# A change to a kernel

A Trainium2 kernel in Tile for eight cores. Each change is traced through the code before it is run; then its result is given, and at the end why.

## The inputs

From the reference program:

~~~python
D_MODEL = 1024
BATCH = 1
SEQ = 4096
DEPTH = 1
CHUNK = 64
Q_BLOCK = 128
FOX_HEADS = 8
FOX_HEAD_DIM = 64
FOX_WIDTH = FOX_HEADS * FOX_HEAD_DIM
RET_HEADS = 4
RET_HEAD_DIM = 128
RET_WIDTH = RET_HEADS * RET_HEAD_DIM
D_MIX = FOX_WIDTH + RET_WIDTH
SPLIT_SIZES = [FOX_WIDTH, FOX_WIDTH, FOX_WIDTH, FOX_WIDTH, FOX_HEADS, RET_WIDTH, RET_WIDTH, RET_WIDTH, RET_WIDTH]
D_IN = sum(SPLIT_SIZES)
ROPE_BASE = 10000.0
NORM_EPS = 1e-6
GN_EPS = 1e-5
kernel_name = "hybrid_fox_retention_block"
_drawn_inputs = setup_float32
def setup_float32(seed: int = 0) -> dict:
    key = jax.random.key(0)
    kx, kg1, kin, kfb, kout, kg2 = jax.random.split(key, 6)
    x = jax.random.normal(kx, (BATCH, SEQ, D_MODEL), jnp.float32)
    pre_norm_gain = 1.0 + 0.02 * jax.random.normal(kg1, (DEPTH, D_MODEL), jnp.float32)
    w_in = jax.random.normal(kin, (DEPTH, D_MODEL, D_IN), jnp.float32) * (D_MODEL ** -0.5)
    fox_forget_bias = jnp.linspace(1.0, 6.0, FOX_HEADS, dtype=jnp.float32)[None, :] + 0.01 * jax.random.normal(kfb, (DEPTH, FOX_HEADS), jnp.float32)
    w_out = jax.random.normal(kout, (DEPTH, D_MIX, D_MODEL), jnp.float32) * (D_MIX ** -0.5)
    post_norm_gain = 1.0 + 0.02 * jax.random.normal(kg2, (DEPTH, D_MODEL), jnp.float32)
    return {"x": x, "pre_norm_gain": pre_norm_gain, "w_in": w_in, "fox_forget_bias": fox_forget_bias, "w_out": w_out, "post_norm_gain": post_norm_gain}
def setup_float32(seed=0):
    import zlib
    import numpy as np
    out = dict(_drawn_inputs(seed))
    spreads = {}
    factors = {}
    for name, (base, spread) in spreads.items():
        noise = np.random.default_rng([zlib.crc32(name.encode()), seed]).standard_normal(out[name].shape)
        drawn = base * np.exp(spread * noise) if base else spread * noise
        out[name] = __import__('jax').numpy.asarray(drawn.astype(out[name].dtype))
    for name, factor in factors.items():
        out[name] = (out[name] * factor).astype(out[name].dtype)
    return out
def setup_inputs():
    return {k: jnp.asarray(v).astype(jnp.bfloat16) for k, v in setup_float32(0).items()}
~~~

## The kernel

This version passes the check below.

~~~python
import numpy as np
import ml_dtypes
import concourse.bass as bass
import concourse.tile as tile
from concourse import mybir
from concourse.libnrt import (
    PhysicalAddress,
    crosses_d2d,
    get_dma_mask_from_physical,
    logical_to_physical_core_id,
)
from concourse.kernels.custom_comms.mesh import (
    tile_mesh_allgather_device,
    tile_mesh_alltoall_device,
)
BF = mybir.dt.bfloat16
F32 = mybir.dt.float32
ACT = mybir.ActivationFunctionType
ALU = mybir.AluOpType
AX = mybir.AxisListType
GROUPS = [list(range(8))]
NP_BF = ml_dtypes.bfloat16
AXES = ("core_a", "core_b", "hbm")
VW = 68
def input_shard_spec():
    return {"x": (None, AXES, None)}
def _tables():
    lg = np.log1p(-np.exp(np.linspace(np.log(1.0 / 32), np.log(1.0 / 512), 4)))
    inv = 1.0 / (10000.0 ** (np.arange(64) / 64.0))
    ang = np.arange(4096)[:, None] * inv[None, :]
    cos, sin = np.cos(ang), np.sin(ang)
    rope = np.stack([cos, -sin, sin], 1).reshape(8, 4, 128, 3, 64).transpose(0, 2, 1, 3, 4)
    rope = np.ascontiguousarray(rope.reshape(8, 128, 768)).astype(NP_BF)
    i = np.arange(128)
    sc = 128.0 ** -0.5
    dec = np.zeros((128, 4, 4, 128))
    for h in range(4):
        for d in range(4):
            m = np.exp(lg[h] * np.abs(128 * d + i[None, :] - i[:, None]))
            if d == 0:
                m = m * ((i[:, None] // 64) <= (i[None, :] // 64))
            dec[:, h, d, :] = m * sc
    dec = dec.reshape(128, 2048).astype(NP_BF)
    loc = np.arange(512)
    qdec = np.exp(lg[:, None] * (loc[None, :] + 1.0))
    qdec = np.broadcast_to(qdec.reshape(1, 2048), (128, 2048)).astype(NP_BF)
    kdec = np.exp(lg[None, None, :] * (511.0 - (np.arange(4)[None, :, None] * 128 + i[:, None, None]))) * sc
    kdec = kdec.reshape(128, 16).astype(np.float32)
    wst = np.zeros((8, 8, 4))
    for r in range(8):
        for s in range(r):
            wst[r, s] = np.exp(lg * 512.0 * (r - 1 - s))
    wst = np.broadcast_to(wst.reshape(8, 1, 32), (8, 128, 32)).astype(np.float32)
    tri = (i[:, None] <= i[None, :]).astype(NP_BF)
    ident = np.eye(128).astype(NP_BF)
    neg = np.where(i[:, None] > i[None, :], -1e30, 0.0).astype(NP_BF)
    ones = np.ones((128, 128)).astype(NP_BF)
    blk = np.zeros((128, 2))
    blk[:64, 0] = 1
    blk[64:, 1] = 1
    cst = np.concatenate([tri, ident, neg, ones, blk.astype(NP_BF)], axis=1)
    return rope, dec, np.ascontiguousarray(qdec), kdec, np.ascontiguousarray(wst), cst
def kernel(tc, ins, outs):
    nc = tc.nc
    out = outs[0]
    rope_np, dec_np, qdec_np, kdec_np, wst_np, cst_np = _tables()
    rope_d = nc.inline_tensor(rope_np, name="ropetab")
    dec_d = nc.inline_tensor(dec_np, name="dectab")
    qdec_d = nc.inline_tensor(qdec_np, name="qdectab")
    kdec_d = nc.inline_tensor(kdec_np, name="kdectab")
    wst_d = nc.inline_tensor(wst_np, name="wsttab")
    cst_d = nc.inline_tensor(cst_np, name="csttab")
    x = ins["x"][0]
    w_in = ins["w_in"][0].rearrange("(k p) c -> p k c", p=128)
    w_out = ins["w_out"][0].rearrange("(k p) c -> p k c", p=128)
    pid = nc.sync.partition_id()
    from contextlib import ExitStack
    with ExitStack() as es:
        cp = es.enter_context(tc.sbuf_pool(name="const", bufs=1))
        wk = es.enter_context(tc.sbuf_pool(name="work", bufs=2))
        pp = es.enter_context(tc.sbuf_pool(name="pt", bufs=3))
        ps_s = es.enter_context(tc.psum_pool(name="ps_s", bufs=2))
        ps_a = es.enter_context(tc.psum_pool(name="ps_a", bufs=1))
        ps_g = es.enter_context(tc.psum_pool(name="ps_g", bufs=2))
        def T(name, shape, dt=BF, tag="", bufs=None):
            return cp.tile(shape, dt, name=name, tag=tag or name, bufs=bufs)
        xin = T("xin", [128, 4, 1024])
        cst = T("cst", [128, 514])
        g1b = T("g1b", [128, 1024])
        nc.scalar.dma_start(out=cst[:, 0:256], in_=cst_d[:, 0:256])
        for t in range(4):
            nc.sync.dma_start(out=xin[:, t, :], in_=x[t * 128:(t + 1) * 128, :])
        nc.scalar.dma_start(out=g1b[:], in_=ins["pre_norm_gain"][0:1, :].broadcast_to([128, 1024]))
        nc.scalar.dma_start(out=cst[:, 256:514], in_=cst_d[:, 256:514])
        tri, ident, neg, ones = cst[:, 0:128], cst[:, 128:256], cst[:, 256:384], cst[:, 384:512]
        def wload(name, c0, n, eng):
            t = T(name, [128, 8, n], tag="w" if n == 512 else "", bufs=4 if n == 512 else None)
            for k in ((0, 4), (4, 8)) if name == "wfv" else ((0, 8),):
                eng.dma_start(out=t[:, k[0]:k[1]], in_=w_in[:, k[0]:k[1], c0:c0 + n])
            return t
        wfv = wload("wfv", 1024, 512, nc.sync)
        wff = wload("wff", 2048, 8, nc.gpsimd)
        fbb = T("fbb", [128, 8])
        nc.gpsimd.dma_start(out=fbb[:], in_=ins["fox_forget_bias"][0:1, :].broadcast_to([128, 8]))
        wfk = wload("wfk", 512, 512, nc.sync)
        wfq = wload("wfq", 0, 512, nc.sync)
        wrk = wload("wrk", 2568, 512, nc.sync)
        rope = T("rope", [128, 4, 3, 64])
        nc.sync.dma_start(out=rope[:], in_=rope_d[bass.ds(pid, 1)].rearrange("o p (t c d) -> p (o t) c d", t=4, c=3))
        kdec = T("kdec", [128, 4, 4], F32)
        nc.sync.dma_start(out=kdec[:], in_=kdec_d[:, :].rearrange("p (t h) -> p t h", t=4))
        wst = T("wst", [128, 8, 4], F32)
        nc.sync.dma_start(out=wst[:], in_=wst_d[bass.ds(pid, 1)].rearrange("o p (r h) -> p (o r) h", r=8))
        wrv = wload("wrv", 3080, 512, nc.sync)
        wrq = wload("wrq", 2056, 512, nc.sync)
        dec = T("dec", [128, 4, 512])
        nc.sync.dma_start(out=dec[:], in_=dec_d[:, :].rearrange("p (h c) -> p h c", h=4))
        qdec = T("qdec", [128, 4, 512])
        nc.sync.dma_start(out=qdec[:], in_=qdec_d[:, :].rearrange("p (h c) -> p h c", h=4))
        wfz = wload("wfz", 1536, 512, nc.sync)
        wrz = wload("wrz", 3592, 512, nc.sync)
        wo = T("wo", [128, 8, 1024])
        nc.sync.dma_start(out=wo[:], in_=w_out)
        g2b = T("g2b", [128, 1024])
        nc.sync.dma_start(out=g2b[:], in_=ins["post_norm_gain"][0:1, :].broadcast_to([128, 1024]))
        mhalf = T("mhalf", [128, 16], F32)
        nc.vector.memset(mhalf[:], -0.5)
        def rsqrt(o, i, n):
            nc.gpsimd.tensor_tensor(out=o, in0=i, in1=mhalf[:, 0:n], op=ALU.pow)
        ENG = mybir.EngineType
        from collections import deque
        from itertools import chain
        es.enter_context(tc.manual_schedule(engines={ENG.PE, ENG.Activation, ENG.DVE, ENG.Pool}))
        xT = T("xT", [128, 8, 512])
        KT = T("KT", [128, 8, 512])
        QT = T("QT", [128, 8, 512])
        nc.gpsimd.memset(QT[64:128].rearrange("p r c -> p (r c)").bitcast(F32), 0.0)
        v_send = T("v_send", [128, 8, 4, VW], tag="vsz")
        one32 = T("one32", [128, 32], F32)
        nc.vector.memset(one32[:], 1.0)
        pf = ps_a.tile([128, 4, 8], F32, name="acc0")
        warm = T("warm", [128, 1], F32)
        nc.scalar.activation(warm[:], one32[:, 0:1], ACT.Square)
        ring = {"wide": True, "n": 0}
        def gtile(shape, dt=F32):
            ring["n"] += 1
            if ring["wide"] and ring["n"] % 2:
                return ps_s.tile(shape, dt, name="st")
            return ps_g.tile(shape, dt, name="g")
        def proj_mm(p, w, t, ks=range(8)):
            for k in ks:
                nc.tensor.matmul(p[:], lhsT=xT[:, k, t * 128:(t + 1) * 128], rhs=w[:, k, :], start=(k == 0), stop=(k == 7))
        def proj_nat(w, t):
            p = gtile([128, 512], F32)
            proj_mm(p, w, t)
            return p
        def norm_stat(t):
            ssq = wk.tile([128, 1], F32, name="ssq", bufs=4)
            if t != 1:
                sq = wk.tile([128, 1024], BF, name="y")
                nc.scalar.activation(sq[:], xin[:, t, :], ACT.Square, accum_out=ssq[:])
            else:
                sqv = wk.tile([128, 1024], BF, name="y")
                nc.vector.scalar_tensor_tensor(out=sqv[:], in0=xin[:, t, :], scalar=1.0, in1=xin[:, t, :], op0=ALU.mult, op1=ALU.mult, accum_out=ssq[:])
            return ssq
        def norm_rstd(ssq):
            ms = wk.tile([128, 1], F32, name="ms", bufs=4)
            nc.vector.tensor_scalar(ms[:], ssq[:], 1.0 / 1024, 1e-6, op0=ALU.mult, op1=ALU.add)
            rstd = wk.tile([128, 1], F32, name="rstd", bufs=4)
            rsqrt(rstd[:], ms[:], 1)
            return rstd
        def norm_scale(t, rstd):
            xs = wk.tile([128, 1024], BF, name="xs")
            nc.vector.scalar_tensor_tensor(out=xs[:], in0=xin[:, t, :], scalar=rstd[:], in1=g1b[:], op0=ALU.mult, op1=ALU.mult)
            return xs
        def norm_tr(t, xs):
            pt = gtile([128, 8, 128], BF)
            for k in range(8):
                nc.tensor.transpose(pt[:, k, :], xs[:, k * 128:(k + 1) * 128], ident)
            nc.scalar.copy(out=xT[:, :, t * 128:(t + 1) * 128], in_=pt[:])
        def v_tile(t):
            for k in range(8):
                nc.tensor.matmul(pf[:, t, :], lhsT=xT[:, k, t * 128:(t + 1) * 128], rhs=wff[:, k, :], start=(k == 0), stop=(k == 7), skip_group_check=True)
            p = proj_nat(wfv, t)
            nc.vector.tensor_copy(out=v_send[:, :, t, 0:64], in_=p[:].rearrange("p (h d) -> p h d", h=8))
        sqs = [norm_stat(t) for t in (0, 1, 2, 3)]
        rstds = [norm_rstd(q) for q in sqs[:2]]
        xs0 = norm_scale(0, rstds[0])
        xs1 = norm_scale(1, rstds[1])
        rstds += [norm_rstd(q) for q in sqs[2:]]
        norm_tr(0, xs0)
        norm_tr(1, xs1)
        xs2 = norm_scale(2, rstds[2])
        v_tile(0)
        norm_tr(2, xs2)
        xs3 = norm_scale(3, rstds[3])
        norm_tr(3, xs3)
        nc.gpsimd.memset(v_send[:, :, :, 64:VW], 2.0)
        nc.gpsimd.memset(KT[64:128].rearrange("p r c -> p (r c)").bitcast(F32), 0.0)
        nc.gpsimd.memset(KT[64:66, :, :], 1.0)
        for t in range(1, 4):
            v_tile(t)
        fl = T("fl", [128, 4, 8], F32)
        nc.vector.tensor_tensor(out=fl[:], in0=pf[:], in1=fbb[:].unsqueeze(1).broadcast_to([128, 4, 8]), op=ALU.add)
        fa = T("fa", [128, 32], F32)
        flf = fl[:].rearrange("p t h -> p (t h)")
        nc.scalar.activation(fa[:], flf, ACT.Abs)
        fe = T("fe", [128, 32], F32)
        nc.scalar.activation(fe[:], fa[:], ACT.Exp, scale=-1.0)
        fln = T("fln", [128, 32], F32)
        nc.scalar.activation(fln[:], fe[:], ACT.Ln, bias=1.0)
        logf = T("logf", [128, 4, 8], F32)
        nc.vector.scalar_tensor_tensor(out=logf[:].rearrange("p t h -> p (t h)"), in0=flf, scalar=0.0, in1=fln[:], op0=ALU.min, op1=ALU.subtract)
        lf_th = logf[:].rearrange("p t h -> p h t")
        nc.vector.tensor_copy(out=v_send[:, :, :, 65], in_=lf_th)
        nc.vector.tensor_tensor(out=v_send[:, :, :, 66], in0=lf_th, in1=v_send[:, :, :, 65], op=ALU.subtract)
        Vr = T("Vr", [128, 32, VW])
        tile_mesh_alltoall_device(tc, Vr[:].rearrange("p (r t) c -> p r (t c)", r=8), v_send[:].rearrange("p r t c -> p r (t c)"), replica_groups=GROUPS)
        for which, w in ((1, wfk), (0, wfq)):
            qk_send = T(f"qk_send{which}", [64, 8, 512], tag="big", bufs=2)
            for m in range(4):
                p = gtile([128, 512], F32)
                for k in range(8):
                    nc.tensor.matmul(p[:], lhsT=w[:, k, m * 128:(m + 1) * 128], rhs=xT[:, k, :], start=(k == 0), stop=(k == 7))
                sc = 1.0 if which else 0.125
                nc.scalar.activation(qk_send[:, 2 * m, :], p[0:64, :], ACT.Copy, scale=sc)
                nc.vector.tensor_scalar(qk_send[:, 2 * m + 1, :], p[64:128, :], sc, None, op0=ALU.mult)
            tile_mesh_alltoall_device(tc, (KT if which else QT)[0:64], qk_send[:], replica_groups=GROUPS)
        qT = T("qT", [128, 4, 512])
        kT = T("kT", [128, 4, 512])
        kd = T("kd", [128, 4, 512], tag="kdz")
        rv = T("rv", [128, 4, 512])
        def rope_mul(which, t, p):
            pb = wk.tile([128, 4, 2, 64], BF, name="pb", tag="th")
            nc.scalar.copy(out=pb[:].rearrange("p h c d -> p (h c d)"), in_=p[:])
            a = wk.tile([128, 4, 2, 64], BF, name="rota")
            bb = wk.tile([128, 4, 2, 64], BF, name="rotb")
            nc.vector.tensor_tensor(out=a[:].rearrange("p h c d -> p (h c) d"), in0=pb[:].rearrange("p h c d -> p (h c) d"), in1=rope[:, t, 0:1, :].broadcast_to([128, 8, 64]), op=ALU.mult)
            for c in range(2):
                nc.vector.tensor_tensor(out=bb[:, :, c, :], in0=pb[:, :, 1 - c, :], in1=rope[:, t, 1 + c:2 + c, :].broadcast_to([128, 4, 64]), op=ALU.mult)
            rot = wk.tile([128, 512], BF, name="rot")
            nc.vector.tensor_tensor(out=rot[:], in0=a[:].rearrange("p h c d -> p (h c d)"), in1=bb[:].rearrange("p h c d -> p (h c d)"), op=ALU.add)
            if which:
                for h in range(4):
                    nc.vector.tensor_scalar(kd[:, t, h * 128:(h + 1) * 128], rot[:, h * 128:(h + 1) * 128], kdec[:, t, h:h + 1], None, op0=ALU.mult)
            return rot
        def ret_tr(which, t, rot, eng):
            pt = gtile([128, 4, 128], BF)
            for h in range(4):
                nc.tensor.transpose(pt[:, h, :], rot[:, h * 128:(h + 1) * 128], ident)
            dst = (kT if which else qT)[:, :, t * 128:(t + 1) * 128]
            if eng == "act":
                nc.scalar.copy(out=dst, in_=pt[:])
            else:
                nc.vector.tensor_copy(out=dst, in_=pt[:])
        pn = ps_a.tile([128, 3, 32], F32, name="acc0")
        hl = T("hl", [128, 2, 32])
        rows = T("rows", [64, 128])
        negc = T("negc", [128, 32], F32)
        cg = T("cg", [128, 32], F32)
        def c_mm():
            pc = gtile([128, 2, 32], F32)
            for a, m in ((0, tri), (1, ones)):
                for c in (65, 66):
                    nc.tensor.matmul(pc[:, a, :], lhsT=m, rhs=Vr[:, :, c], start=(c == 65), stop=(c == 66), skip_group_check=True)
            cc = T("cc", [128, 2, 32], F32)
            nc.vector.tensor_copy(out=cc[:], in_=pc[:])
            incl = T("incl", [128, 32], F32)
            nc.vector.tensor_tensor_scan(out=incl[:], data0=one32[:], data1=cc[:, 1, :], initial=0.0, op0=ALU.mult, op1=ALU.add)
            nc.vector.tensor_tensor(out=cg[:], in0=incl[:], in1=cc[:, 1, :], op=ALU.subtract)
            nc.vector.tensor_tensor(out=cg[:], in0=cg[:], in1=cc[:, 0, :], op=ALU.add)
            nc.vector.tensor_scalar(negc[:], cg[:], -1.0, None, op0=ALU.mult)
        def qk_prod(r):
            prod = wk.tile([64, 2, 512], BF, name="xs")
            nc.vector.tensor_tensor(out=prod[:], in0=QT[0:64, r:r + 2, :], in1=KT[0:64, r:r + 2, :], op=ALU.mult)
            return prod
        def qk_norm_mm(col, r, prod):
            for i in range(8):
                nc.tensor.matmul(pn[:, col, 4 * r + i:4 * r + i + 1], lhsT=prod[:, i // 4, (i % 4) * 128:(i % 4 + 1) * 128], rhs=ones[0:64, 0:1], start=True, stop=True, skip_group_check=True)
        def r_rows():
            rr = T("rr", [128, 32], F32)
            nc.vector.tensor_tensor(out=rr[:], in0=cg[:], in1=pn[:, 0, :], op=ALU.subtract)
            nc.vector.tensor_copy(out=hl[:, 0, :], in_=rr[:])
            nc.vector.tensor_tensor(out=hl[:, 1, :], in0=rr[:], in1=hl[:, 0, :], op=ALU.subtract)
        def r_put():
            pr = gtile([64, 128], BF)
            nc.tensor.transpose(pr[:], hl[:].rearrange("p a j -> p (a j)"), ident)
            nc.vector.tensor_copy(out=rows[:], in_=pr[:])
            for a in range(2):
                nc.sync.dma_start(
                    out=QT[64 + a:65 + a].rearrange("o r (t i) -> o (r t) i", t=4),
                    in_=rows[32 * a:32 * a + 32, :])
        e_all = T("e_all", [128, 8, 512], tag="w", bufs=4)
        prev = None
        for t in range(4):
            rot = rope_mul(1, t, proj_nat(wrk, t))
            if prev is not None:
                ret_tr(1, t - 1, prev, "dve")
            prev = rot
            p = proj_nat(wrv, t)
            nc.scalar.copy(out=rv[:, t, :], in_=p[:])
        pe = ps_a.tile([128, 4, 128], F32, name="acc1")
        def e_mm():
            for h in range(4):
                for t in range(4):
                    nc.tensor.matmul(pe[:, h, :], lhsT=kd[:, t, h * 128:(h + 1) * 128], rhs=rv[:, t, h * 128:(h + 1) * 128], start=(t == 0), stop=(t == 3), skip_group_check=True)
            e_send = T("e_send", [128, 512])
            nc.scalar.copy(out=e_send[:], in_=pe[:].rearrange("p h d -> p (h d)"))
            tile_mesh_allgather_device(tc, e_all[:], e_send[:], "R p f -> S p R f", replica_groups=GROUPS)
        p = proj_nat(wrq, 0)
        ret_tr(1, 3, prev, "act")
        e_mm()
        rot = rope_mul(0, 0, p)
        c_mm()
        p = proj_nat(wrq, 1)
        ret_tr(0, 0, rot, "act")
        pr0 = qk_prod(0)
        pr2 = qk_prod(2)
        qk_norm_mm(0, 0, pr0)
        qk_norm_mm(0, 2, pr2)
        pr4 = qk_prod(4)
        pr6 = qk_prod(6)
        rot = rope_mul(0, 1, p)
        p = proj_nat(wrq, 2)
        qk_norm_mm(0, 4, pr4)
        qk_norm_mm(0, 6, pr6)
        r_rows()
        ret_tr(0, 1, rot, "act")
        rot = rope_mul(0, 2, p)
        r_put()
        p = proj_nat(wrq, 3)
        ret_tr(0, 2, rot, "act")
        rot3 = rope_mul(0, 3, p)
        o_recvs = [None] * 4
        def units(b):
            us, room = [], [0, 0]
            for j in range(32):
                rj, tj = divmod(j, 4)
                rm = rj if tj <= b else rj + 1
                if rm > 7:
                    continue
                if rm < 4:
                    us.append([(j, rm, 0)])
                    continue
                n = 8 - rm
                bank = next((k for k in range(2) if room[k] >= n), None)
                if bank is None:
                    us.append([])
                    room, bank = [4, 4], 0
                c0 = 4 * bank + 4 - room[bank]
                us[-1].append((j, rm, c0 - rm))
                room[bank] -= n
            return us
        def attention(b):
            acc0 = ps_a.tile([128, 4, 65], F32, name="acc0")
            acc1 = ps_a.tile([128, 4, 65], F32, name="acc1")
            accs = (acc0, acc1)
            pend = []
            def av(unit, P):
                for j, rm, sh in unit:
                    for r in range(rm, 8):
                        c0 = (r + sh) * 128
                        nc.tensor.matmul(accs[r // 4][:, r % 4, :], lhsT=P[:, c0:c0 + 128], rhs=Vr[:, j, 0:65], start=(j == 0 and r % 4 == 0), stop=(j == 4 * r + b), skip_group_check=True)
            def qk(unit):
                st = ps_s.tile([128, 1024], F32, name="st")
                P = pp.tile([128, 1024], BF, name="P")
                for j, rm, sh in unit:
                    rj, tj = divmod(j, 4)
                    lhs = KT[:, rj, tj * 128:(tj + 1) * 128]
                    for hf in range(2):
                        r0, r1 = max(rm, 4 * hf), 4 * hf + 4
                        if r0 >= r1:
                            continue
                        diag = tj == b and r0 <= rj < r1
                        nc.tensor.matmul(st[:, (r0 + sh) * 128:(r1 + sh) * 128], lhsT=lhs, rhs=QT[:, r0:r1, b * 128:(b + 1) * 128], start=True, stop=not diag, skip_group_check=True)
                        if diag:
                            nc.tensor.matmul(st[:, (rj + sh) * 128:(rj + sh + 1) * 128], lhsT=ident, rhs=neg, start=False, stop=True, skip_group_check=True)
                for j, rm, sh in unit:
                    c0, c1 = (rm + sh) * 128, (8 + sh) * 128
                    nc.scalar.activation(P[:, c0:c1], st[:, c0:c1], ACT.Exp, bias=negc[:, j:j + 1])
                return P
            for u in units(b):
                P = qk(u)
                pend.append((u, P))
                if len(pend) > 2:
                    av(*pend.pop(0))
                n = sum(8 - rm for _, rm, _ in u)
                yield n * 102, n * 107 + 60 * len(u)
            for i, a in enumerate(pend):
                yield 600, 1000
                av(*a)
            o_send = wk.tile([128, 8, 64], BF, name="o_send")
            for hf in range(2):
                rec = wk.tile([128, 4], F32, name="rec")
                nc.vector.reciprocal(rec[:], accs[hf][:, :, 64])
                nc.vector.tensor_tensor(out=o_send[:, 4 * hf:4 * hf + 4, :], in0=accs[hf][:, :, 0:64], in1=rec[:].unsqueeze(2).broadcast_to([128, 4, 64]), op=ALU.mult)
            o_recv = T(f"o_recv{b}", [128, 8, 64])
            tile_mesh_alltoall_device(tc, o_recv[:], o_send[:], replica_groups=GROUPS)
            o_recvs[b] = o_recv
        szr = T("szr", [128, 4, 512], tag="kdz")
        szf = T("szf", [128, 4, 512], tag="vsz")
        mixT = T("mixT", [128, 8, 512], tag="w", bufs=4)
        scd = T("scd", [128, 4, 1280], tag="p12")
        soff = (0, 512, 896, 1152)
        qg = T("qg", [128, 4, 512])
        ew = e_all
        def gate(w, g, t):
            p = gtile([128, 512], F32)
            for k in (0, 2, 4):
                proj_mm(p, w, t, range(k, k + 2))
                yield ("mid", 525)
            proj_mm(p, w, t, range(6, 8))
            th = wk.tile([128, 512], BF, name="th", tag="th")
            nc.scalar.activation(th[:], p[:], ACT.Tanh, scale=0.5)
            nc.vector.scalar_tensor_tensor(out=g[:, t, :], in0=th[:], scalar=1.0, in1=p[:], op0=ALU.add, op1=ALU.mult)
            yield 525
        def to_mixT(src, e0, t):
            pt = gtile([128, 4, 128], BF)
            for h in range(4):
                nc.tensor.transpose(pt[:, h, :], src[:, h * 128:(h + 1) * 128], ident)
            nc.vector.tensor_copy(out=mixT[:, e0:e0 + 4, t * 128:(t + 1) * 128], in_=pt[:])
        def ret_out(t, res):
            p = gtile([128, 4, 128], F32)
            for h in range(4):
                for a in range(t + 1):
                    nc.tensor.matmul(p[:, h, :], lhsT=scd[:, h, soff[a] + (t - a) * 128:soff[a] + (t - a + 1) * 128], rhs=rv[:, a, h * 128:(h + 1) * 128], start=(a == 0), stop=False, skip_group_check=True)
                nc.tensor.matmul(p[:, h, :], lhsT=qg[:, h, t * 128:(t + 1) * 128], rhs=ew[:, 0, h * 128:(h + 1) * 128], start=False, stop=True, skip_group_check=True)
                if h < 3:
                    yield ("mid", (t + 2) * 66)
            oret = wk.tile([128, 4, 128], F32, name="oret")
            nc.vector.tensor_copy(out=oret[:], in_=p[:])
            yield (t + 2) * 66
            st6 = wk.tile([128, 4, 6], F32, name="st6")
            mv = wk.tile([128, 4, 2], F32, name="mv")
            for h in range(4):
                nc.vector.bn_stats(st6[:, h, :], oret[:, h, :])
            for h in range(4):
                nc.vector.bn_aggr(mv[:, h, :], st6[:, h, :])
            ve = wk.tile([128, 4], F32, name="ve")
            nc.vector.tensor_scalar(ve[:], mv[:, :, 1], 4.0, 4e-5, op0=ALU.mult, op1=ALU.add)
            rs = wk.tile([128, 4], F32, name="rs")
            rsqrt(rs[:], ve[:], 4)
            yield ("lag", 2500)
            on = wk.tile([128, 512], BF, name="on")
            for h in range(4):
                nc.vector.tensor_scalar(on[:, h * 128:(h + 1) * 128], oret[:, h, :], mv[:, h, 0:1], rs[:, h:h + 1], op0=ALU.subtract, op1=ALU.mult)
            mr = wk.tile([128, 512], BF, name="mr")
            nc.vector.tensor_tensor(out=mr[:], in0=on[:], in1=szr[:, t, :], op=ALU.mult)
            res.append(mr)
            yield 0
        ov = out[0].rearrange("(r t p) d -> t p r d", r=8, t=4)
        def gather_y(t, y, s):
            w = s.stop - s.start
            y_all = T("y_all", [128, 7, w], tag="big", bufs=2)
            with tc.collective(replica_groups=GROUPS, shared_outs=[y_all[:]], sems=2, alternate_barrier_sems=True) as cc:
                for arm in tc.SwitchCoreId([ENG.Pool, ENG.SP], n=128):
                    rank = arm.logical % 8
                    base = arm.logical - rank
                    phys = [logical_to_physical_core_id(base + r, arm.node_id_4) for r in range(8)]
                    adr = [PhysicalAddress.from_phys(p, node_id=arm.node_id_4) for p in phys]
                    mask = [get_dma_mask_from_physical(p, phys[0]) for p in phys]
                    far = [int(crosses_d2d(a.pnc, adr[0].pnc)) for a in adr]
                    if rank == 0:
                        nc.sync.dma_start(out=ov[t][:, 0, s], in_=y[:, s])
                        cc.wait_entry_barrier(synchronizes=[y_all[:]])
                        for grp in range(2):
                            cores = [r for r in range(1, 8) if far[r] == grp]
                            if not cores:
                                continue
                            runs = []
                            for r in cores:
                                if runs and runs[-1][1] == r:
                                    runs[-1][1] = r + 1
                                else:
                                    runs.append([r, r + 1])
                            cc.wait_inc(cc.sems[grp], sum(bin(mask[r]).count("1") for r in cores), acquire=[y_all[:, a - 1:e - 1] for a, e in runs])
                            for a, e in runs:
                                nc.sync.dma_start(out=ov[t][:, a:e, s], in_=y_all[:, a - 1:e - 1])
                    else:
                        cc.remote_dma(y_all[:, rank - 1, :], y[:, s], remote_sem=cc.sems[far[rank]], pid=adr[0].pnc, routing_id=adr[0].rid, dma_engine_mask=mask[rank])
        def out_tile(t):
            last = t == 3
            mf = wk.tile([128, 512], BF, name="mf", bufs=1)
            p0 = [gtile([128, 512], F32) for _ in range(2)] if last else None
            def half(p, n, es):
                for e in es:
                    nc.tensor.matmul(p[:], lhsT=mixT[:, e, t * 128:(t + 1) * 128], rhs=wo[:, e, n * 512:(n + 1) * 512], start=(e == 4), stop=(e == 3))
            if last:
                for n in range(2):
                    half(p0[n], n, (4, 5, 6, 7))
            nc.vector.tensor_tensor(out=mf[:], in0=o_recvs[t][:].rearrange("p h d -> p (h d)"), in1=szf[:, t, :], op=ALU.mult)
            if not last:
                yield ("lag", 2000)
            to_mixT(mf, 0, t)
            yield ("lag", 260 if last else 1500)
            ph = []
            ss2 = wk.tile([128, 2], F32, name="ss2")
            y = wk.tile([128, 1024], BF, name="y")
            for n in range(2):
                if last:
                    p = p0[n]
                else:
                    p = gtile([128, 512], F32)
                    for es in ((4, 5), (6, 7), (0, 1)):
                        half(p, n, es)
                        yield ("mid", 525)
                half(p, n, (0, 1, 2, 3) if last else (2, 3))
                s = slice(n * 512, (n + 1) * 512)
                nc.scalar.activation(y[:, s], p[:], ACT.Square, accum_out=ss2[:, n:n + 1])
                yt = wk.tile([128, 512], F32, name="yt")
                nc.vector.tensor_tensor(out=yt[:], in0=p[:], in1=g2b[:, s], op=ALU.mult)
                ph.append(yt)
                yield 525
            ms = wk.tile([128, 1], F32, name="ms", bufs=4)
            nc.vector.tensor_tensor(out=ms[:], in0=ss2[:, 0:1], in1=ss2[:, 1:2], op=ALU.add)
            nc.vector.tensor_scalar(ms[:], ms[:], 1.0 / 1024, 1e-6, op0=ALU.mult, op1=ALU.add)
            rstd = wk.tile([128, 1], F32, name="rstd", bufs=4)
            rsqrt(rstd[:], ms[:], 1)
            if not last:
                yield ("lag", 2500)
            for n in range(2):
                s = slice(n * 512, (n + 1) * 512)
                nc.vector.scalar_tensor_tensor(out=y[:, s], in0=ph[n][:], scalar=rstd[:], in1=xin[:, t, s], op0=ALU.mult, op1=ALU.add)
                if last:
                    gather_y(t, y, s)
            if not last:
                gather_y(t, y, slice(0, 1024))
        def scores():
            for h in range(4):
                nc.vector.tensor_tensor(out=qg[:, h], in0=qT[:, h], in1=qdec[:, h], op=ALU.mult)
                for a in range(4):
                    n = (4 - a) * 128
                    p = gtile([128, 512], F32)
                    nc.tensor.matmul(p[:, 0:n], lhsT=kT[:, h, a * 128:(a + 1) * 128], rhs=qT[:, h, a * 128:512], start=True, stop=True)
                    nc.vector.tensor_tensor(out=scd[:, h, soff[a]:soff[a] + n], in0=p[:, 0:n], in1=dec[:, h, 0:n], op=ALU.mult)
                    yield n / 1.95
        def state_in():
            for c in range(4):
                r2 = slice(2 * c, 2 * c + 2)
                nc.gpsimd.tensor_tensor(out=ew[:, r2].rearrange("p r (h d) -> p (r h) d", h=4), in0=e_all[:, r2].rearrange("p r (h d) -> p (r h) d", h=4), in1=wst[:, r2].rearrange("p r h -> p (r h)").unsqueeze(2).broadcast_to([128, 8, 128]), op=ALU.mult)
            for n in (4, 2, 1):
                nc.gpsimd.tensor_tensor(out=ew[:, 0:n, :], in0=ew[:, 0:n, :], in1=ew[:, n:2 * n, :], op=ALU.add)
        def weave(main, side):
            for d in main:
                yield d if isinstance(d, tuple) else ("mid", d)
                e = next(side, None)
                if e is not None:
                    yield ("mid", e)
            yield from side
        sched = {"now": 0.0, "budget": 0.0, "mid": None, "mixed": set()}
        main, ready = deque(), []
        def ret_task(t):
            mr = []
            yield from ret_out(t, mr)
            yield ("lag", 3500)
            to_mixT(mr[0], 4, t)
            sched["mixed"].add(t)
            yield 260
        def first_tr():
            ret_tr(0, 3, rot3, "dve")
            yield 260
        main.extend([
            gate(wrz, szr, 0),
            first_tr(),
            weave(chain(gate(wfz, szf, 0), gate(wrz, szr, 1), gate(wfz, szf, 1), gate(wrz, szr, 2)), scores()),
            ret_task(0),
            gate(wfz, szf, 2),
            ret_task(1),
            gate(wrz, szr, 3),
            ret_task(2),
            gate(wfz, szf, 3),
            ret_task(3),
        ])
        def pick():
            if sched["mid"]:
                return sched["mid"]
            for i, (at, task) in enumerate(ready):
                if at <= sched["now"]:
                    return ready.pop(i)[1]
            return main.popleft() if main else None
        def pump(drain=False):
            while sched["budget"] > 0 or drain:
                task = pick()
                if task is None:
                    if drain and ready:
                        sched["now"] = min(at for at, _ in ready)
                        continue
                    return
                d = next(task, None)
                sched["mid"] = None
                if d is None:
                    continue
                kind, ns = d if isinstance(d, tuple) else ("go", d)
                if kind == "lag":
                    ready.append((sched["now"] + ns, task))
                    continue
                sched["budget"] -= ns
                sched["now"] += ns
                if kind == "mid":
                    sched["mid"] = task
                else:
                    main.appendleft(task)
        RATIO = 0.55
        state_in()
        sched["budget"] = 3500.0
        pump()
        ring["wide"] = False
        sent = {}
        for b in range(4):
            for pe_ns, act_ns in attention(b):
                fill = max(RATIO * pe_ns, act_ns - pe_ns)
                for t in [t for t, at in sent.items() if sched["now"] - at > 17000 and t in sched["mixed"]]:
                    del sent[t]
                    ready.insert(0, (0.0, out_tile(t)))
                sched["budget"] += fill
                sched["now"] += pe_ns
                pump()
            if b < 3:
                sent[b] = sched["now"]
        ring["wide"] = True
        for t in list(sent):
            ready.append((0.0, out_tile(t)))
        pump(drain=True)
        for _ in out_tile(3):
            pass
~~~

## The check

Each version is built for the chip and then run in the instruction-level simulator with its race detector on. The run must end, and the outputs must be finite and agree with the reference within bounds. A version can fail by a data race, a semaphore race, a deadlock, NaN or inf, wrong values, a read of memory that it has not written, or a refusal by the build. The simulator fills memory that was never written with NaN and refuses most reads of bytes that still belong to an earlier tile. Tile gives a tile its slot at its first write; tiles of one tag take their slots in the order in which the code first writes them, while other ready work may be reordered; a deadlock over slots is found when the kernel is built. The race detector takes semaphore waits and drains, with what follows from them, as order. Queue order serves between TensorE's matmuls and transposes, except in the row-tile case below; on another engine it does not order a compute instruction's write after an earlier compute instruction's read, whatever the distance. It also counts as data races, when nothing orders them, two engines on one PSUM bank and 32-partition quadrant, reads included; two matmuls from different row tiles of one tiling mode into one bank and quadrant; and two Pool instructions in which different Q7 cores both read or both write the same 16 partitions, the cores being counted from each operand's start partition. A wait on an engine's compute instruction covers its earlier compute instructions. Most reads of SBUF or PSUM bytes last written under another tensor's name are refused, padding included.

## Change 1, to the kernel above

~~~diff
--- before.py
+++ after.py
@@ -128,6 +128,8 @@
         def rsqrt(o, i, n):
             nc.gpsimd.tensor_tensor(out=o, in0=i, in1=mhalf[:, 0:n], op=ALU.pow)
         ENG = mybir.EngineType
+        I32 = mybir.dt.int32
+        LIMIT = 60.0
         from collections import deque
         from itertools import chain
         es.enter_context(tc.manual_schedule(engines={ENG.PE, ENG.Activation, ENG.DVE, ENG.Pool}))
@@ -282,23 +284,40 @@
             nc.vector.tensor_tensor(out=rr[:], in0=cg[:], in1=pn[:, 0, :], op=ALU.subtract)
             nc.vector.tensor_copy(out=hl[:, 0, :], in_=rr[:])
             nc.vector.tensor_tensor(out=hl[:, 1, :], in0=rr[:], in1=hl[:, 0, :], op=ALU.subtract)
-        def r_put():
+        def r_put(dst):
             pr = gtile([64, 128], BF)
             nc.tensor.transpose(pr[:], hl[:].rearrange("p a j -> p (a j)"), ident)
             nc.vector.tensor_copy(out=rows[:], in_=pr[:])
             for a in range(2):
                 nc.sync.dma_start(
-                    out=QT[64 + a:65 + a].rearrange("o r (t i) -> o (r t) i", t=4),
+                    out=dst[64 + a:65 + a].rearrange("o r (t i) -> o (r t) i", t=4),
                     in_=rows[32 * a:32 * a + 32, :])
         e_all = T("e_all", [128, 8, 512], tag="w", bufs=4)
+        def sq_piece(i):
+            src = (KT if i < 4 else QT)[0:64, 2 * (i % 4):2 * (i % 4) + 2, :]
+            t = wk.tile([64, 2, 512], BF, name="sqp", tag="y")
+            nc.scalar.activation(t[:], src, ACT.Square)
+            return t
+        def sq_mm(i, t):
+            qk_norm_mm(2 if i < 4 else 1, 2 * (i % 4), t)
         prev = None
+        sqt = {}
         for t in range(4):
-            rot = rope_mul(1, t, proj_nat(wrk, t))
+            p = proj_nat(wrk, t)
+            if t == 3:
+                sq_mm(1, sqt.pop(1))
+            rot = rope_mul(1, t, p)
+            if t > 1:
+                sqt[2 * t - 4] = sq_piece(2 * t - 4)
             if prev is not None:
                 ret_tr(1, t - 1, prev, "dve")
             prev = rot
             p = proj_nat(wrv, t)
+            if t > 1:
+                sq_mm(2 * t - 4, sqt.pop(2 * t - 4))
             nc.scalar.copy(out=rv[:, t, :], in_=p[:])
+            if t > 1:
+                sqt[2 * t - 3] = sq_piece(2 * t - 3)
         pe = ps_a.tile([128, 4, 128], F32, name="acc1")
         def e_mm():
             for h in range(4):
@@ -308,14 +327,19 @@
             nc.scalar.copy(out=e_send[:], in_=pe[:].rearrange("p h d -> p (h d)"))
             tile_mesh_allgather_device(tc, e_all[:], e_send[:], "R p f -> S p R f", replica_groups=GROUPS)
         p = proj_nat(wrq, 0)
+        sq_mm(3, sqt.pop(3))
         ret_tr(1, 3, prev, "act")
         e_mm()
         rot = rope_mul(0, 0, p)
+        sqt[4], sqt[5] = sq_piece(4), sq_piece(5)
         c_mm()
+        pr0 = qk_prod(0)
+        pr2 = qk_prod(2)
         p = proj_nat(wrq, 1)
         ret_tr(0, 0, rot, "act")
-        pr0 = qk_prod(0)
-        pr2 = qk_prod(2)
+        sq_mm(4, sqt.pop(4))
+        sq_mm(5, sqt.pop(5))
+        sqt[6], sqt[7] = sq_piece(6), sq_piece(7)
         qk_norm_mm(0, 0, pr0)
         qk_norm_mm(0, 2, pr2)
         pr4 = qk_prod(4)
@@ -324,13 +348,47 @@
         p = proj_nat(wrq, 2)
         qk_norm_mm(0, 4, pr4)
         qk_norm_mm(0, 6, pr6)
+        sq_mm(6, sqt.pop(6))
+        sq_mm(7, sqt.pop(7))
         r_rows()
+        nm = T("nm", [128, 2])
+        nc.vector.tensor_reduce(out=nm[:], in_=pn[:, 1:3, :], op=ALU.max, axis=AX.X)
         ret_tr(0, 1, rot, "act")
         rot = rope_mul(0, 2, p)
-        r_put()
+        r_put(QT)
         p = proj_nat(wrq, 3)
+        pm = gtile([1, 2, 128], F32)
+        for c in range(2):
+            nc.tensor.matmul(pm[:, c, :], lhsT=nm[:, c:c + 1], rhs=ident, start=True, stop=True, skip_group_check=True)
+        mm = T("mm", [1, 4], F32)
+        nc.vector.tensor_reduce(out=mm[:, 0:2], in_=pm[:], op=ALU.max, axis=AX.X)
+        nc.vector.tensor_tensor(out=mm[:, 2:3], in0=mm[:, 0:1], in1=mm[:, 1:2], op=ALU.mult)
+        unsafe = T("unsafe", [1, 1], I32)
+        nc.vector.tensor_scalar(unsafe[:], mm[:, 2:3], (0.5 * LIMIT) ** 2, None, op0=ALU.is_gt)
         ret_tr(0, 2, rot, "act")
         rot3 = rope_mul(0, 3, p)
+        def true_max():
+            nc.vector.tensor_copy(out=hl[:, 0, :], in_=negc[:])
+            nc.vector.tensor_tensor(out=hl[:, 1, :], in0=negc[:], in1=hl[:, 0, :], op=ALU.subtract)
+            r_put(KT)
+            nc.vector.memset(QT[64:66], 1.0)
+            rr = T("rrm", [128, 32], F32)
+            for jq in range(32):
+                r, t = divmod(jq, 4)
+                mx = wk.tile([128, 8], F32, name="mx")
+                for rk in range(r + 1):
+                    n = 512 if rk < r else (t + 1) * 128
+                    p = gtile([128, 512], F32)
+                    nc.tensor.matmul(p[:, 0:n], lhsT=QT[:, r, t * 128:(t + 1) * 128], rhs=KT[:, rk, 0:n], start=True, stop=rk < r, skip_group_check=True)
+                    if rk == r:
+                        nc.tensor.matmul(p[:, n - 128:n], lhsT=neg, rhs=ident, start=False, stop=True, skip_group_check=True)
+                    nc.vector.tensor_reduce(out=mx[:, rk:rk + 1], in_=p[:, 0:n], op=ALU.max, axis=AX.X)
+                nc.vector.tensor_reduce(out=rr[:, jq:jq + 1], in_=mx[:, 0:r + 1], op=ALU.max, axis=AX.X)
+            nc.vector.tensor_scalar(rr[:], rr[:], -1.0, None, op0=ALU.mult)
+            nc.vector.tensor_copy(out=hl[:, 0, :], in_=rr[:])
+            nc.vector.tensor_tensor(out=hl[:, 1, :], in0=rr[:], in1=hl[:, 0, :], op=ALU.subtract)
+            r_put(QT)
+            nc.vector.memset(KT[64:66], 1.0)
         o_recvs = [None] * 4
         def units(b):
             us, room = [], [0, 0]
@@ -604,6 +662,8 @@
         state_in()
         sched["budget"] = 3500.0
         pump()
+        with tc.If(nc.values_load(unsafe[0:1, 0:1], min_val=0, max_val=1) > 0):
+            true_max()
         ring["wide"] = False
         sent = {}
         for b in range(4):
~~~

### Trace

1. Hunks in order.
   - `I32`, `LIMIT` are constants.
   - `r_put(dst)` takes its DMA target as a parameter.
   - `sq_piece` squares 64-partition pieces of KT/QT on ScalarE into work tag "y". `sq_mm` reduces them into `pn` columns 1 and 2. The k/v loop and the wrq section interleave eight of these.
   - `pr0`/`pr2` move before `proj_nat(wrq, 1)`.
   - New tiles are `nm` (bf16 [128,2]), `pm` (PSUM [1,2,128]), `mm` and `unsafe` (int32).
   - `true_max` uses `hl`, `rows`, rows 64:66 of KT and QT, `rrm`, `mx`, and 144 score gtiles plus two from `r_put`.
   - `tc.If(nc.values_load(...) > 0)` is placed after the first `pump()`.

2. Piece schedule.
   - t=2: piece 0 is made, `sq_mm(0)` pops it, then piece 1 is made.
   - t=3: `sq_mm(1)`, piece 2, `sq_mm(2)`, piece 3.
   - After the loop: `sq_mm(3)`, then pieces 4 and 5, their matmuls, pieces 6 and 7, their matmuls.
   - Every pop has its key. At most two pieces live in "y" with two slots. A piece is 2*512*2 = 2048 B, the same as `y`, so the slot does not grow.

3. Can the piece order deadlock? At t=2, PE reaches `sq_mm(0)` after the wrv projection. It needs ScalarE's `sq_piece(0)`, which precedes the rv copy on ScalarE and needs only the KT all-to-all, issued much earlier. Pieces 4 and 5 need QT's all-to-all, also issued before this loop. Piece 6 needs piece 4's slot, freed by `sq_mm(4)`, which is earlier on PE. No wait points backwards.

4. `pn` coverage.
   - `sq_mm(i)` passes column 2 for KT, 1 for QT, and r = 2*(i%4), so 4*r+i runs 0..7, 8..15, 16..23, 24..31.
   - Both columns are full before `nm` reads `pn[:, 1:3, :]`, since `sq_mm(7)` precedes it.
   - `pn` takes the acc0 slot of `pf`. Its first write is now earlier, but `pf`'s reader `fl` lies well before it.
   - Each matmul is a one-instruction group with `start=True`. The Trainium skill's PSUM page says such a start clears bits and not data, so earlier columns survive.
   - All writers of `pn` use K=64 at partition 0, hence one row tile. VectorE's two reads are ordered against the PE writes by Tile's bank tracking.

5. The moved `pr0`/`pr2`: `prod` in "xs" needs two slots, and `pr4`/`pr6` come after `qk_norm_mm(0, 0, pr0)` and `(0, 2, pr2)`. The order of first writes still matches the releases.

6. The bound. `pm[:, c, :]` is nm's column times the identity, a [1,128] row at partition 0. Both columns are written before `mm[:, 0:2]`, and `mm[:, 2:3]` is written before `unsafe`. The bf16 output of `nm` is a max, not a sum, so nothing accumulates at low precision. TensorE reads bf16 from SBUF and VectorE reads PSUM and writes SBUF, all permitted.

7. Which way does the branch go? k has about unit variance over 64 dims, so its squared norm has mean near 64 and maximum near 130. q carries 0.125, so its maximum is near 2. The product is near 250, and the threshold is (0.5*60)**2 = 900. The body is therefore expected to be skipped on all cores, but it still has to build.

8. Would the body be right if taken?
   - KT rows 64/65 become hi and lo of -c, and QT rows 64/65 become ones.
   - `lhsT=QT`, `rhs=KT` gives queries on partitions and q·k-c.
   - `lhsT=neg, rhs=ident` gives neg transposed, -1e30 where key > query.
   - `mx[:, 0:r+1]` is fully written before its read, and `rr` gets 32 columns.
   - Then -max goes to QT rows and ones to KT rows. Exp's bias `negc` completes q·k - c - max. The values match softmax.

9. Slots at the If. Which tiles are open?
   - Budget is 3500. gate(wrz,0) costs 2100 and first_tr 260, leaving 1140. The weave then spends 525, 263 and 525, ending at about -173.
   - gate(wfz,0) is therefore suspended with its gtile holding k=0..3, and `true_max` allocates 146 gtiles while that slot stays held.
   - If slots went strictly round-robin, the fourth gtile after it would wait for a release behind the If.
   - Tile allocates from a free pool. In narrow mode a held gate tile and successive `scores` tiles already share the two ps_g slots, and that order would block under strict rotation. One free slot in the held pool is enough, since each score tile is released by its `tensor_reduce`. The held bank is not touched inside, so its accumulation bits stay.

10. Order around the If. VectorE writes `unsafe`, and the load follows as a tracked read. QT/KT rows are written by DMA and VectorE inside the block and read by attention afterwards. These are ordinary tile accesses that Tile tracks across the discrete block. How the builder balances semaphores for a skipped block with SP DMAs is not printed; conditional blocks are a supported form.

11. Space, with 32 B rounding.
    - const: xin 8192, cst 1056, g1b 2048, w 32768, wff 128, fbb 32, rope 1536, kdec 64, wst 128, dec and qdec 8192, wo 16384, g2b 2048, mhalf 64, xT/KT/QT 24576, vsz 4352, one32 and warm 160, five forget tiles 640, Vr 4352, big 28672, qT/kT/kdz/rv 16384, small c-tiles 1152, e_send 1024, o_recv 4096, scd 10240, qg 4096. Sum 172384.
    - work is 31744 plus 896 for small tiles; pt is 6144. Total 211168.
    - Growth: nm, mm, unsafe 96, rrm 128, mx 64, so 288. New total 211456 against about 212,800, leaving about 1,300 B. Buffers inside the collective helpers are not printed.
    - PSUM stays at eight banks, as no tag is added.

12. Weighing. No printed line gives a race, an unwritten read or a wrong value. The riskiest new access is the conditional block with an open PSUM tile across it, closed by free-pool slots and by the block using other banks. The remaining doubt is the builder's treatment of the If under manual scheduling. The forecast is a pass.

Verdict before the run: it passes the check (chance of passing: 77 in 100).

### Result

The version deadlocked.

~~~text
concourse.bass_interp.DeadlockException: Deadlock detected!
Tile st_930 (needed by I-927, BassTileConditionalBlock from kernel.py::665) is waiting for a slot of tag 'st' (without tag= or offset=, a tile's tag is its name) of pool 'ps_s' (bufs=2); only 1 of that tag's slots is held (by st_904), but this control-flow block can't start until as many are free as its body uses.
If the tiles on a line above must be live at the same time, raise bufs= for their tag or give some of them another tag.
Core 0, ins I-1478, InstMatmult from kernel.py::433 deadlocked waiting for instruction I-1473, InstMemset from kernel.py::391 to complete in instruction I-1478
Core 0, ins I-1478, InstMatmult from kernel.py::433 deadlocked waiting for instruction I-935, InstMemset from kernel.py::374 to complete in instruction I-1478
Core 0, ins I-1478, InstMatmult from kernel.py::433 deadlocked waiting for instruction I-934, InstDMACopy from kernel.py::292 to complete in instruction I-1478
Core 0, ins I-1478, InstMatmult from kernel.py::433 deadlocked waiting for instruction I-1472, InstDMACopy from kernel.py::292 to complete in instruction I-1478
Core 0, ins I-1478, InstMatmult from kernel.py::433 deadlocked waiting for instruction I-1461, InstMatmult from kernel.py::382 to start in instruction I-1478
Core 0, ins I-1478, InstMatmult from kernel.py::433 deadlocked waiting for instruction I-927, BassTileConditionalBlock from kernel.py::665 to start in instruction I-1478
Core 0, ins I-1479, InstMatmult from kernel.py::435 deadlocked waiting for instruction I-1461, InstMatmult from kernel.py::382 to start in instruction I-1479
Core 0, ins I-1479, InstMatmult from kernel.py::435 deadlocked waiting for instruction I-1478, InstMatm
~~~

## Trying a fix

The block from line 665, `tc.If`, needs `st_930`, but `st_904` holds one of the two slots of tag 'st', and the block starts only when as many are free as its body uses. With `ring["wide"]` true, the 146 `gtile` calls of `true_max` alternate between 'st' and 'g', so both 'st' slots must be free. The budget of 3500 pays 2100 for `gate(wrz, szr, 0)` and 260 for `first_tr`, then suspends `gate(wfz, szf, 0)` inside its projection. Its tile, evidently `st_904`, is released only by the Tanh and multiply that the code places behind the If. Change 1 set this off by placing the If after `pump()`. The repair must enter the block with no `gtile` open. Before `pump()` every earlier projection and transpose has its reader already, and `unsafe` is written.

~~~diff
--- before.py
+++ after.py
@@ -661,8 +661,8 @@
         RATIO = 0.55
         state_in()
+        with tc.If(nc.values_load(unsafe[0:1, 0:1], min_val=0, max_val=1) > 0):
+            true_max()
         sched["budget"] = 3500.0
         pump()
-        with tc.If(nc.values_load(unsafe[0:1, 0:1], min_val=0, max_val=1) > 0):
-            true_max()
         ring["wide"] = False
         sent = {}
~~~

At the new place all accesses of earlier 'st' and 'g' tiles precede the block, so both slots of each tag can become free; `rot3` stays live, but the body does not use its tag. The body takes 144 + 2 tiles, an even number, so the alternation afterwards is unchanged, and no space is added. The remaining risk is a fault that the build stopped short of, in the conditional block, its DMAs or the new reductions. A pass is expected. Chance of passing: 80 in 100.

The patched version passed the check.

The run confirms that with the If ahead of the first `pump()` the build finds slots for the block and the check passes; it did not run on a chip. The patch cures the fault and keeps the whole change. The try's "must enter the block with no `gtile` open" asks for more than the rule does: an open 'st' tile would not hold back a body that takes only 'g' tiles. It gives up the chance that the first pump's gate and score work goes ahead of the block. The values of `true_max` stay unproven if, as step 7 expects, the body was skipped.

## Why change 1 failed

The rule that decides the case is in the message: a control-flow block starts only when as many slots of a tag are free as its body uses. One free slot, reused by turns, is not enough for it. Before the change no printed block whose body takes 'st' or 'g' tiles stood between the steps of a suspended gate. The gate's later matmuls, Tanh and product could therefore follow in straight-line order and free its tile.

On a chip. The build stops while the instructions are being ordered, so no program exists and nothing reaches a chip.

The trace in hindsight. Step 9 went wrong. It found the open gate tile with the right budget arithmetic and asked the right question, then closed it with "One free slot in the held pool is enough". That carried the one-at-a-time behaviour of straight-line code over to an If. The comparison with gate and `scores` tiles sharing ps_g concerned instructions outside any block.

Step 12 rightly named the block with the open PSUM tile across it as the riskiest access, but repeated the error by closing it with "free-pool slots". Its "block using other banks" is also false as a safeguard: the block asks for the held tag's slots too. Step 9's "The held bank is not touched inside" does not help either, since the block can't start until both 'st' slots are free and one of them is the held one.

To carry over. When a Tile If is inserted, find which pool tiles are still open there; between pumped generators, run the budget to see it. Any open tile that the If's body does not itself use, and whose release is issued after the If, must leave its tag as many free slots as the body uses for its new tiles.
